# A change to a kernel

A Trainium2 kernel in Tile for eight cores. Each change is traced through the code before it is run; then its result is given, and at the end why.

## The inputs

From the reference program:

~~~python
D_MODEL = 1024
BATCH = 1
SEQ = 512
DEPTH = 2
D_FF = 2816
N_EVEN = (DEPTH + 1) // 2
N_ODD = DEPTH // 2
S5_WIDTH = D_MODEL // 2
S5_GROUP = 16
S5_GROUPS = S5_WIDTH // S5_GROUP
S5_STATE = 64
GLA_HEADS = 4
GLA_DK = D_MODEL // 4 // GLA_HEADS
GLA_DV = D_MODEL // 2 // GLA_HEADS
GLA_RANK = 16
GLA_GATE_NORM = 16.0
RET_HEADS = 8
RET_DK = D_MODEL // RET_HEADS
RET_DV = 2 * D_MODEL // RET_HEADS
ROPE_BASE = 10000.0
CHUNK = 64
EPS = 1e-6
AB_IN = S5_WIDTH + 2 * GLA_HEADS * GLA_DK + 2 * GLA_HEADS * GLA_DV + 2 * GLA_RANK
AB_OUT = S5_WIDTH + GLA_HEADS * GLA_DV
RET_IN = 2 * RET_HEADS * RET_DK + 2 * RET_HEADS * RET_DV
RET_OUT = RET_HEADS * RET_DV
kernel_name = 'hybrid_s5_gla_retention_macaron_encoder'
_first_inputs = setup_float32
_narrow_inputs = setup_float32
~~~

The reference program's inputs, by name, type and shape, before any split over the cores:

~~~text
x: bfloat16 [1, 512, 1024]
ffn1_norm: bfloat16 [2, 1024]
ffn1_w1: bfloat16 [2, 1024, 5632]
ffn1_w2: bfloat16 [2, 2816, 1024]
mix_norm: bfloat16 [2, 1024]
ffn2_norm: bfloat16 [2, 1024]
ffn2_w1: bfloat16 [2, 1024, 5632]
ffn2_w2: bfloat16 [2, 2816, 1024]
ab_w_in: bfloat16 [1, 1024, 2080]
s5_lambda_re: bfloat16 [1, 2, 32, 64]
s5_lambda_im: bfloat16 [1, 2, 32, 64]
s5_b_re: bfloat16 [1, 2, 32, 64, 16]
s5_b_im: bfloat16 [1, 2, 32, 64, 16]
s5_c_re: bfloat16 [1, 2, 32, 16, 64]
s5_c_im: bfloat16 [1, 2, 32, 16, 64]
s5_log_dt: bfloat16 [1, 2, 32]
s5_d: bfloat16 [1, 512]
s5_w_glu: bfloat16 [1, 512, 512]
gla_w_gk: bfloat16 [1, 2, 16, 256]
gla_b_gk: bfloat16 [1, 2, 256]
gla_norm: bfloat16 [1, 512]
ab_w_out: bfloat16 [1, 1024, 1024]
ret_w_in: bfloat16 [1, 1024, 6144]
ret_norm: bfloat16 [1, 2048]
ret_w_out: bfloat16 [1, 2048, 1024]
final_norm: bfloat16 [1024]
~~~

## The kernel

This version passes the check below. Parts that the changes do not touch are left out, as marked.

~~~python
import math
import numpy as np
import ml_dtypes
from concourse import mybir
import concourse.bass as bass
BF = mybir.dt.bfloat16
F32 = mybir.dt.float32
I32 = mybir.dt.int32
ACT = mybir.ActivationFunctionType
OP = mybir.AluOpType
GROUPS = [list(range(8))]
EPS = 1e-6
# ... lines 13 to 16 left out
N_KX = 10
# ... lines 18 to 29 left out
def _tables():
# ... lines 31 to 33 left out
    t["ident"] = bf(np.eye(128))
# ... lines 35 to 46 left out
    same = (j // 64) == (i // 64)
# ... lines 48 to 64 left out
    for h in range(8):
        d = np.where(ii >= jj, np.exp((ii - jj) * lg[h]), np.exp((jj - ii) * lg[7 - h])) * 128 ** -0.5
        dm.append(d.reshape(4, 128, 512).transpose(1, 0, 2).reshape(128, 2048))
    t["decay"] = bf(np.concatenate(dm, 0))
    return t
def kernel(tc, ins, outs):
    nc = tc.nc
    pid = nc.partition_id()
    V, S, T = nc.vector, nc.scalar, nc.tensor
    tabs = {k: nc.inline_tensor(v, name="tab_" + k) for k, v in _tables().items()}
    out = outs[0]
    with tc.sbuf_pool(name="cst", bufs=1) as cst, tc.sbuf_pool(name="wk", bufs=2) as wk, \
# ... lines 77 to 81 left out
        def Q(shape, dt=F32):
            return psm.tile(shape, dt, name="sm")
# ... lines 84 to 86 left out
        for hf in range(2):
            ld(xin[hf * 32:(hf + 1) * 32, :], ins["x"][0, bass.ds(pid * 32 + hf * 256, 32), :])
        ident = cst.tile([128, 128], BF, name="ident")
        ld(ident[:], tabs["ident"][:, :], S)
# ... lines 91 to 100 left out
        for nm in ("s5_lambda_re", "s5_lambda_im"):
            r = cst.tile([128, 2, 2], BF, name=nm)
            ld(r[:], ins[nm][0, :, :, :].rearrange("d (gp q) n -> (q n) d gp", q=2), nc.gpsimd)
            lam.append(r)
        kk = cst.tile([128, 2, 73], F32, name="c_kk")
        ld(kk[:], tabs["kk"][:, :].rearrange("p (d k) -> p d k", d=2), nc.gpsimd)
        S.preload_act_table_set("natural_log_exp_and_others")
        pieces = []
        def later(dst, src):
# ... lines 110 to 112 left out
            pieces.append((dst, src, n))
# ... lines 114 to 125 left out
        def take(n, gate=None):
            for _ in range(min(n, len(pieces))):
                pump(pieces[0][2] / 1024, gate)
        def load_to(t, gate):
            nm = t[:].tensor.name
            last = max([i for i, p in enumerate(pieces) if p[0].tensor.name == nm], default=-1)
            while last >= 0:
                last -= pump(1, gate)
# ... lines 134 to 150 left out
        ffw = [load_ffn(0, ins["ffn1_w1"], ins["ffn1_w2"], 0, 8)]
# ... lines 152 to 159 left out
        for nm in ("s5_c_re", "s5_c_im"):
# ... lines 161 to 163 left out
            cmat.append(r)
        bmat = []
        for nm in ("s5_b_re", "s5_b_im"):
# ... lines 167 to 169 left out
            bmat.append(r)
# ... lines 171 to 195 left out
        wglu = cst.tile([128, 8, 512], BF, name="wglu", tag="bigB")
        wab = cst.tile([128, 8, 1024], BF, name="wab", tag="bigA")
        for k in (0, 4):
            later(wglu[64:128, k:k + 4], ins["s5_w_glu"][0, k * 64:k * 64 + 256, :].rearrange("(r p) f -> p r f", p=64))
# ... lines 200 to 203 left out
        ffw.append(load_ffn(1, ins["ffn2_w1"], ins["ffn2_w2"], 0, 4))
        wro = [cst.tile([128, n, 1024], BF, name="wro%d" % k, tag=t) for k, (n, t) in enumerate(((8, "bigA"), (4, "bigB"), (4, "bigD")))]
        wro_k = lambda k: wro[0][:, k] if k < 8 else wro[k // 4 - 1][:, k % 4]
        def load_wro(k):
            w = wro[max(0, k // 4 - 1)]
# ... lines 209 to 212 left out
        ffw.append(load_ffn(2, ins["ffn1_w1"], ins["ffn1_w2"], 1, 4))
# ... lines 214 to 228 left out
        ffw.append(load_ffn(3, ins["ffn2_w1"], ins["ffn2_w2"], 1, 4))
        f3 = [pieces.pop(f3) for _ in range(len(pieces) - f3)]
# ... lines 231 to 236 left out
        def warm(n):
            w = Q([128, 512])
            for _ in range(n):
                T.matmul(w[:], wz[:, 0:128], wz[:], start=True, stop=True)
# ... lines 241 to 243 left out
        def s5_tables():
# ... lines 245 to 270 left out
            S.preload_act_table_set('silu_and_others')
# ... lines 272 to 373 left out
            wv = one.tile([128, 4, 2, 8, 16], BF, name='s5_wv', tag='s5_wv')
            tmp = [one.tile([128, 2, 9, 16], F32, name='s5_tp%d' % k, tag=('s5_tp0', 's5_tp1', 'qk1', 'Tb')[k]) for k in range(4)]
            GP = nc.gpsimd
            pt['wv'], pt['tmp'], pt['bbb'], pt['bb'] = wv, tmp, bbb, bb
# ... lines 378 to 394 left out
        def s5_inw():
            tmp, wv, bb = pt['tmp'], pt['wv'], pt['bb']
            t8 = [t[:, :, 0:8, :] for t in tmp]
            for d in range(2):
                gs = slice(2 * d, 2 * d + 2)
                pr, pi = powers(d, 7, -1, 8) if d == 0 else powers(d, 0, 8, 8)
                b0, b1 = (bb[:, q, gs, :].unsqueeze(2).to_broadcast([128, 2, 8, 16]) for q in range(2))
                for k, (x, y) in enumerate(((pr, b0), (pi, b1), (pr, b1), (pi, b0))):
                    V.tensor_tensor(t8[k], x, y, OP.mult)
                    yield 4
                V.tensor_tensor(wv[:, gs, 0], t8[0], t8[1], OP.subtract)
                yield 4
                V.tensor_tensor(wv[:, gs, 1], t8[2], t8[3], OP.add)
                yield 4
        def s5_cmat():
            need(*cmat)
            cps = Q([128, 2, 4, 16], BF)
            for q in range(2):
                for dg in range(4):
                    d, gp = divmod(dg, 2)
                    T.transpose(cps[:, q, dg, :], cmat[q][:, d, gp * 2:gp * 2 + 2, :].rearrange('p g n -> p (g n)'), ident[0:16, 0:16])
            cT = pt['cT'] = s5f('cT', [128, 3, 4, 16])
            V.tensor_copy(cT[:, 0:2], cps[:])
            V.tensor_scalar(cT[:, 2], cT[:, 1], -1.0, None, OP.mult)
            pt['CA'] = s5f('CA', [128, 4, 2, 9, 16], BF)
            for _ in s5_outw(nc.gpsimd, 1, [one.tile([128, 2, 9, 16], F32, name='s5_tq%d' % k, tag=t)
                                            for k, t in enumerate(('E0', 'E1', 'sp', 'qk0'))]):
                pass
        def s5_outw(E, d, tmp):
            gs, CA = slice(2 * d, 2 * d + 2), pt['CA']
            pr, pi = powers(d, 0, 9, 9) if d == 0 else powers(d, 8, -1, 9)
            c0, c1, cn = (pt['cT'][:, q, gs, :].unsqueeze(2).to_broadcast([128, 2, 9, 16]) for q in range(3))
            for k, (x, y) in enumerate(((pr, c0), (pi, c1), (pr, cn), (pi, c0))):
                E.tensor_tensor(tmp[k][:], x, y, OP.mult)
                yield 4
            for q in range(2):
                E.tensor_tensor(CA[:, gs, q], tmp[2 * q][:], tmp[2 * q + 1][:], OP.subtract)
                yield 4
# ... lines 433 to 443 stand in the diff
            need(dsk, zin)
# ... lines 445 to 464 stand in the diff
                        V.tensor_tensor(mid[:], halves[g2][:, :, 112:128], kv[:, g2, :, 112:128], OP.add)
                        yield
                        V.tensor_copy(kv[:, g2, :, 0:112], halves[g2][:, :, 0:112])
                        yield
                        for gp in range(2):
                            g = gp * 2 + g2
                            V.scalar_tensor_tensor(kx[:, g, 7, :], ident[0:16, 0:16], dsk[:, g:g + 1], mid[:, gp, :], OP.mult, OP.add)
                            yield
            yield
            tp = Q([128, 4, 128])
            for s in range(8):
                T.matmul(tp[:], zin[0:16, 0, 112 - 16 * s:240 - 16 * s], kx[:, :, 7 - s:15 - s, :].rearrange('p g t q -> p g (t q)'), start=s == 0, stop=s == 7)
            TG = f('TG', [128, 4, 128], BF)
            S.activation(TG[:], tp[:], ACT.Copy)
            yield
            pt['TG'] = TG
        def ab_consts():
            o = {
                "us": one.tile([97, 512], BF, name="us"), "sog": one.tile([64, 512], F32, name="sog", tag="sog"), "og": one.tile([64, 512], F32, name="og", tag="og"),
                "v": one.tile([128, 4, 128], BF, name="v_sb"), "ki": one.tile([128, 512], BF, name="ki", tag="ki"),
                "qd": one.tile([128, 2, 512], BF, name="qd"), "vz": one.tile([128, 2, 4, 128], BF, name="vz"), "dc": one.tile([128, 8], F32, name="dc"),
                "sm": one.tile([128, 2, 2, 2, 128], BF, name="sm"),
            }
            V.memset(o["us"][96:97, :], 1.0)
            V.memset(o["qd"][:], 0.0)
            V.memset(o["vz"][:], 0.0)
            return o
        def ab_consts2(o):
            for c0 in (160, 288):
                nc.gpsimd.tensor_copy(wa[:, :, c0 + 64:c0 + 128], wa[:, :, c0:c0 + 64])
            o["gn"] = one.tile([64, 1], F32, name="c_gn")
            nc.gpsimd.tensor_copy(o["gn"][:], gnr[:])
        def early():
            fl[0] = s5_tables()
            next(fl[0])
            return ab_consts()
        ones = cst.tile([128, 128], BF, name="ones")
        V.memset(ones[:], 1.0 / 1024)
        o_ab = early()
        xT = cst.tile([128, 2, 8, 32], F32, name="xT")
        xps = Q([128, 8, 64], BF)
        for c in range(8):
            T.transpose(xps[:, c, :], xin[:, c * 128:(c + 1) * 128], ident[0:64, 0:64])
        for hf in range(2):
            V.tensor_copy(xT[:, hf], xps[:, :, hf * 32:(hf + 1) * 32])
        gps = Q([128, 56], BF)
        T.transpose(gps[:], grow[:], ident[0:56, 0:56])
# ... lines 512 to 517 left out
        def fill(n):
            while fl[0] is not None and n > 0:
                c = next(fl[0], 0)
                if c == 0:
                    fl[0] = None
                n -= c or 2
        def rsqrt(E, dst, src, scale, tag, weave=0):
# ... lines 525 to 530 left out
            fill(weave)
            for a, b, d in ((-0.703952253, 1.6819141, y[:]), (-0.5, 1.5, dst)):
                E.tensor_tensor(t[:], y[:], y[:], OP.mult)
                fill(weave)
                if E is V:
                    E.scalar_tensor_tensor(t[:], t[:], a, m[:], OP.mult, OP.mult)
                    fill(weave)
                    E.scalar_tensor_tensor(d, t[:], b, y[:], OP.add, OP.mult)
                    fill(weave)
# ... lines 540 to 544 left out
        def bcast(dst, src, stream, before=None, **kw):
# ... lines 546 to 552 left out
        def nchain(hf, gi, update, E=V):
# ... lines 554 to 564 left out
            ms = Q([128, 32])
            for c in range(8):
                T.matmul(ms[:], ones[:], sq[:, c * 32:(c + 1) * 32], start=c == 0, stop=c == 7)
# ... lines 568 to 577 left out
        def chain(hf, gi, update, E=nc.gpsimd):
# ... lines 579 to 591 left out
            ms = Q([128, 32])
            for c in range(8):
                T.matmul(ms[:], ones[:], sq[:, c * 32:(c + 1) * 32], start=c == 0, stop=c == 7)
# ... lines 595 to 609 left out
        def project_out(hf, w, kts, rhs, evac):
# ... lines 611 to 613 left out
            def mm(mp, u, kt):
# ... lines 615 to 617 left out
                T.matmul(pss[mp][:, u, :], w[0:kts[kt], kt, m * 128:(m + 1) * 128], rhs[0:kts[kt], kt, :],
                         start=kt == 0, stop=kt == last)
            for mp in range(4):
                if mp == 0:
                    for m_ in (0, 1):
                        for kt in range(last):
                            mm(m_, 0, kt)
                for kt in range(last if mp < 2 else 0, last + 1):
                    mm(mp, 0, kt)
                for kt in range(last + 1):
                    mm(mp, 1, kt)
# ... lines 629 to 634 left out
        def ffn(hf, w, hook=None):
            w1, w2 = w
            need(w1)
            ev, rr = evs[hf], rrow(hf)
            hid = wk.tile([128, 3, 256], BF, name="hid%d" % hf, bufs=1)
            for mt, mn in enumerate((128, 128, 96)):
                ps = P([128, 2, 256])
                for u in range(2):
                    if hook and u:
                        hook(-1 - mt, g)
                    for c in range(8):
                        g = T.matmul(ps[0:mn, u, :], w1[:, c, u * DFF + mt * 128:u * DFF + mt * 128 + mn],
                                 ev[:, c, :, :], start=c == 0, stop=c == 7)
                tg = ps[:, 0, :]
                if rr is not None:
                    tgt = wk.tile([128, 256], F32, name="tg")
                    V.tensor_tensor(tgt[0:mn], tg[0:mn], rr[0:mn], OP.mult)
                    tg = tgt[:]
                sg = wk.tile([128, 256], F32, name="sg")
                up = ps[:, 1, :]
                fill(6)
                S.activation(sg[0:mn], tg[0:mn], ACT.Silu)
                if rr is not None:
                    upt = wk.tile([128, 256], F32, name="upt")
                    V.scalar_tensor_tensor(upt[0:mn], up[0:mn], 0.5, rr[0:mn], OP.mult, OP.mult)
                    up = upt[:]
                g = V.tensor_tensor(hid[0:mn, mt, :], sg[0:mn], up[0:mn], OP.mult)
                if hook:
                    hook(mt, g)
                fill(10)
                yield
            need(w2)
            def evac(mp, dst, src):
                for u in range(2):
                    if mp % 2 and u and w is not ffw[0]:
                        last[0] = V.tensor_copy(dst[:, u], src[:, u])
                    else:
                        S.activation(dst[:, u], src[:, u], ACT.Copy)
                fill(8)
                if hook:
                    hook(10 + mp, g)
            yield from project_out(hf, w2, (128, 128, 96), hid, evac)
        def upd_ffn(hf):
            def f():
                xv = xT[:, hf].rearrange("p c t -> p (c t)")
                V.tensor_tensor(xv, sss[hf][:].rearrange("p c t -> p (c t)"), xv, OP.add)
            return f
        def upd_half(hf):
            def f():
                xv = xT[:, hf].rearrange("p c t -> p (c t)")
                V.scalar_tensor_tensor(xv, sss[hf][:].rearrange("p c t -> p (c t)"), 0.5, xv, OP.mult, OP.add)
            return f
        def run(g, *others):
            n = 0
            for _ in g:
                for k, o in others:
                    if n >= k:
                        next(o, None)
                n += 1
        def drain(*gs):
# ... lines 695 to 701 stand in the diff
            U = one.tile([128, 4, 64], BF, name="U")
            a = one.tile([128, 2, 2, 2, 64], F32, name="s5c_a", tag="s5_ph")
            b = one.tile([128, 2, 2, 2, 64], F32, name="s5c_b", tag="s5_fs")
            dc, xs, SN = o["dc"], pt["xs"], pt["SN"]
            st = [{}, {}]
            cols = lambda hf: slice(hf * 256, hf * 256 + 256)
            def mm(hf, dst, c0, n):
                for c in range(8):
                    g = T.matmul(dst, wa[:, c, c0:c0 + n], evs[hf][:, c, :, :], start=c == 0, stop=c == 7)
                return g
            def p_us(hf):
                t = P([128, 256])
                mm(hf, t[0:96, :], 0, 96)
                return S.activation(o["us"][0:96, cols(hf)], t[0:96, :], ACT.Copy)
            def p_og(hf):
                t = st[hf]["o"] = P([128, 256])
                mm(hf, t[0:64, :], 96, 64)
            def e_og(hf):
                og = o["og"][:, cols(hf)]
                S.activation(og, st[hf]["o"][0:64, :], ACT.Copy)
                G.tensor_scalar(og, og, -80.0, None, OP.max)
            def p_z(hf):
                z = st[hf]["z"] = Q([128, 256])
                T.matmul(z[:], wgk[64:97, :], o["us"][64:97, cols(hf)], start=True, stop=True)
            def sig_act(hf):
                z = st[hf]["z"]
                sp = st[hf]["sp"] = one.tile([128, 256], F32, name="sp", tag="sp")
                S.activation(sp[:], z[:], ACT.Abs)
                S.activation(sp[:], sp[:], ACT.Exp, scale=-1.0)
                S.activation(sp[:], sp[:], ACT.Ln, bias=1.0)
            def logsig(hf):
                z, sp = st[hf]["z"], st[hf]["sp"]
                V.scalar_tensor_tensor(sp[:], z[:], 0.0, sp[:], OP.min, OP.subtract)
            def cumsum(hf):
                sp = st[hf]["sp"]
                Pc = one.tile([128, 256], F32, name="Pc%d" % hf)
                V.tensor_tensor_scan(Pc[0:64, :], scan0[0:64, 0:256], sp[0:64, :], 0.0, OP.mult, OP.add)
                yield
                V.tensor_tensor_scan(Pc[64:128, ::-1], scan0[64:128, 255::-1], sp[64:128, ::-1], 0.0, OP.mult, OP.add)
                E = st[hf]["E"] = one.tile([128, 2, 256], F32, name="E%d" % hf, tag="E%d" % hf)
                S.activation(E[:, 1, :], Pc[:], ACT.Exp, scale=-1.0 / 16)
                S.activation(E[:, 0, :], Pc[:], ACT.Exp, scale=1.0 / 16)
                S.activation(dc[0:64, hf * 4:hf * 4 + 4], Pc[0:64, 63::64], ACT.Exp, scale=1.0 / 16)
                S.activation(dc[64:128, 4 - hf * 4:8 - hf * 4], Pc[64:128, 192::-64], ACT.Exp, scale=1.0 / 16)
                yield
            def p_qk(hf):
                qk = st[hf]["qk"] = P([128, 2, 256])
                mm(hf, qk[:, 1, :], 288, 128)
                yield
                mm(hf, qk[:, 0, :], 160, 128)
                yield
            def p_v(hf):
                v_ps = P([128, 2, 128])
                for u in range(2):
                    for c in range(8):
                        T.matmul(v_ps[:, u, :], evs[hf][:, c, u * 4:u * 4 + 4, :].rearrange("p r t -> p (r t)"), wa[:, c, 416:544],
# ... lines 758 to 767 stand in the diff
                for d in range(2):
                    r = slice(d * 64, d * 64 + 64)
                    V.scalar_tensor_tensor(o["qd"][r, d, cols(hf)], qk[r, 0, :], 0.125, E[r, 0, :], OP.mult, OP.mult)
            def p_tr(hf):
                kt = P([128, 2, 128], BF)
                for u in range(2):
                    T.transpose(kt[:, u, :], o["ki"][:, hf * 256 + u * 128:hf * 256 + (u + 1) * 128], ident[:])
                kit = st[hf]["kit"] = one.tile([128, 2, 128], BF, name="kit%d" % hf)
                S.activation(kit[:], kt[:], ACT.Copy)
            def p_sc(hf):
                s_ps = st[hf]["s"] = P([128, 2, 2, 128])
                for u in range(2):
                    us_ = slice(hf * 256 + u * 128, hf * 256 + (u + 1) * 128)
                    for d in range(2):
                        T.matmul(s_ps[:, d, u, :], o["ki"][:, us_], o["qd"][:, d, us_], start=True, stop=True)
            def e_sc(hf):
                V.tensor_tensor(o["sm"][:, hf], st[hf]["s"][:], masks[:].unsqueeze(2).to_broadcast([128, 2, 2, 128]), OP.mult)
            def p_kv(hf):
                for c in range(hf * 4, hf * 4 + 4):
                    u = (c // 2) % 2
                    for d in range(2):
                        n = c if d == 0 else 7 - c
                        T.matmul(o["kv"][n // 4][d * 64:d * 64 + 64, n % 4, :], st[hf]["kit"][:, u, d * 64:d * 64 + 64],
                                 o["vz"][:, c % 2, c // 2, :], start=True, stop=True)
            def silu_og(hf):
                sg = one.tile([64, 256], F32, name="sg_%d" % hf, tag="qk%d" % hf)
                og = o["og"][:, cols(hf)]
                S.activation(sg[:], og, ACT.Exp, scale=-1.0)
                S.activation(sg[:], sg[:], ACT.Ln, bias=1.0)
                S.activation(sg[:], sg[:], ACT.Exp, scale=-1.0)
                G.tensor_tensor(o["sog"][:, cols(hf)], sg[:], og, OP.mult)
            def s_in_mm(hf):
                up = st[hf]["up"] = Q([128, 4, 32])
                us = o["us"][0:64, cols(hf)].rearrange("p (c s) -> p s c", s=8)
                for g in range(4):
                    for s in range(8):
                        T.matmul(up[:, g, :], zin[:, g, 112 - 16 * s:240 - 16 * s], us[:, s, :], start=s == 0, stop=s == 7)
            def s_in_ev(hf):
                V.tensor_copy(U[:, :, hf * 32:hf * 32 + 32], st[hf]["up"][:])
# ... lines 807 to 809 left out
            def s_vp(hf):
                vp = st[hf]["vp"] = Q([128, 2, 2, 2, 32])
                for d in range(2):
                    for gp in range(2):
                        for q in range(2):
                            for g2 in range(2):
                                T.matmul(vp[g2 * 64:g2 * 64 + 64, d, q, gp, :], pt["WV"][:, d * 2 + gp, q, g2 * 64:g2 * 64 + 64],
                                         U[:, gp * 2 + g2, hf * 32:hf * 32 + 32], start=True, stop=True)
            def s_rot(hf):
                vp, h = st[hf]["vp"], slice(hf * 32, hf * 32 + 32)
# ... lines 820 to 837 left out
            def s_yp(g2):
                rows = slice(g2 * 64, g2 * 64 + 64)
                yp = Q([128, 2, 64])
                for gp in range(2):
                    g = gp * 2 + g2
                    T.matmul(yp[:, gp, :], pt["TG"][:, g, :], U[:, g, :], start=True, stop=False)
                    for d in range(2):
                        k0 = 1 - d
                        for q in range(2):
                            T.matmul(yp[:, gp, :], pt["CA"][rows, d * 2 + gp, q, k0:k0 + 8, :].rearrange("p k q -> p (k q)"),
                                     xs[rows, d, q, gp, 2 * d:2 * d + 64], start=False, stop=d == 1 and q == 1)
                S.activation(Y[:].rearrange("p (gp g2) c -> p g2 gp c", g2=2)[:, g2], yp[:], ACT.Copy)
            yt_ = []
            def s_out_mm():
                yt = P([128, 512])
                yt_.append(yt)
                for s in range(8):
                    for g in range(4):
                        T.matmul(yt[64:128, :].rearrange("p (c s) -> p s c", s=8)[:, s, :], zout[:, s, 48 - 16 * g:112 - 16 * g],
                                 Y[:, g, :], start=g == 0, stop=g == 3)
            def s_out_ev():
                yt = yt_[0]
                for hf in range(2):
                    S.activation(snd[64:128, :, hf, :], yt[64:128, hf * 256:(hf + 1) * 256].rearrange("p (s t) -> p s t", s=8),
                                 ACT.Gelu_apprx_tanh)
            p_us(0)
            S.preload_act_table_set("natural_log_exp_and_others")
            p_og(0)
            p_z(0)
            sig_act(0)
            s_in(0)
            qk0 = p_qk(0)
            next(qk0)
            next(pend)
            logsig(0)
            cu = cumsum(0)
            next(cu)
            next(pend)
# ... lines 876 to 893 stand in the diff
            e_og(1)
            s_in(1)
# ... lines 896 to 907 stand in the diff
            p_tr(1)
# ... lines 909 to 914 stand in the diff
                kv = o["kv"][n // 4][:, n % 4, :]
                if n == 0:
                    V.tensor_copy(Ust[:, 0, :], kv)
                else:
                    V.scalar_tensor_tensor(Ust[:, n, :], Ust[:, n - 1, :], dc[:, n - 1:n], kv, OP.mult, OP.add)
                S.activation(Tb[:, n + 1, :], Ust[:, n, :], ACT.Copy, scale=dc[:, n:n + 1])
            s_scan()
            state(0)
            state(1)
            e_sc(1)
            s_xs()
            o_ps = [P([128, 256]), Q([128, 256])]
            for tt in range(4):
# ... lines 928 to 941 stand in the diff
                for d in range(2):
                    n = c if d == 0 else 7 - c
                    if n:
# ... lines 945 to 950 stand in the diff
                V.scalar_tensor_tensor(snd[0:64, :, 1 - hf, :], o_ps[1 - hf][0:64].rearrange("p (s t) -> p s t", t=32), o["gn"][:],
                                       o["sog"][:, cols(1 - hf)].rearrange("p (s t) -> p s t", t=32), OP.mult, OP.mult)
            rcv = one.tile([128, 8, 64], BF, name="rcv", tag="rcv")
# ... lines 954 to 960 stand in the diff
            for hf in range(2):
                S.activation(snr[:, :, hf, :], ln[:, cols(hf)].rearrange("p (s t) -> p s t", t=32), ACT.Exp, scale=-0.5)
# ... lines 963 to 969 stand in the diff
            rc2 = one.tile([128, 8, 64], BF, name="rc2", tag="rc2")
            for q in range(2):
# ... lines 972 to 979 stand in the diff
                V.scalar_tensor_tensor(rc2[64:128, rs_], th[64:128, rs_], 1.0, rcv[64:128, rs_], OP.add, OP.mult)
            for q in range(2):
                for m in range(8):
                    for r in range(q * 4, q * 4 + 4):
                        T.matmul(xo[:, m, :], wab[:, r, m * 128:(m + 1) * 128], rc2[:, r, :],
                                 start=q == 0 and m == 0 and r == 0, stop=r == 7, skip_group_check=True)
            def upd(hf):
                return lambda: V.scalar_tensor_tensor(xT[:, hf], xo[:, :, hf * 32:(hf + 1) * 32], 0.5, xT[:, hf], OP.mult, OP.add)
            return upd
        def mixer_ret(pend):
            need(wr, cosT, sinT, dec, rnr)
            G = nc.gpsimd
            qk = one.tile([128, 2, 512], BF, name="qkr", tag="Tb")
            v_sb = one.tile([128, 4, 256], BF, name="rv", tag="E0")
            sog = wk.tile([128, 2, 2, 256], F32, name="rsog", tag="part0", bufs=1)
            stb = one.tile([128, 4, 512], BF, name="rst", tag="Ust")
            rn = one.tile([128, 2], F32, name="rn")
            G.tensor_copy(rn[:], rnr[:])
            lo, hi = slice(0, 64), slice(64, 128)
            def proj(hf):
                cs_ = slice(hf * 256, (hf + 1) * 256)
                ev, rr = evs[hf], rrow(hf)
                rb = rr.unsqueeze(1).to_broadcast([128, 2, 256])
                def mm(dst, c0):
                    for u in range(2):
                        for c in range(8):
                            g = T.matmul(dst[:, u, :], wr[:, c, c0 + u * 128:c0 + (u + 1) * 128], ev[:, c, :, :],
                                     start=c == 0, stop=c == 7)
                    return g
                ps, og = P([128, 2, 256]), P([128, 2, 256])
                g = mm(ps, 0)
                if hf:
                    take(2, g)
                a = one.tile([128, 2, 256], F32, name="rota", tag="s5_ph")
                b = one.tile([128, 2, 256], F32, name="rotb", tag="s5_fs")
                tr = lambda t, r: t[r, cs_].unsqueeze(1).to_broadcast([r.stop - r.start, 2, 256])
                V.tensor_tensor(b[hi], ps[lo], tr(sinT, lo), OP.mult)
                V.tensor_tensor(a[:], ps[:], tr(cosT, slice(0, 128)), OP.mult)
                V.tensor_tensor(b[lo], ps[hi], tr(sinT, hi), OP.mult)
# ... lines 1019 to 1024 left out
                rt_ps = Q([128, 2])
                for u in range(2):
                    T.matmul(rt_ps[:, u:u + 1], rr[0:1, u * 128:(u + 1) * 128], one11[:], start=True, stop=True)
                rt = wk.tile([128, 2], F32, name="rrt")
                S.activation(rt[:], rt_ps[:], ACT.Copy)
                oc = one.tile([128, 2, 256], F32, name="roc", tag="s5_wv")
                S.activation(oc[:], og[:], ACT.Copy)
                pv = P([128, 2, 256])
                for u in range(2):
                    for c in range(8):
                        T.matmul(pv[:, u, :], ev[:, c, u * 4:u * 4 + 4, :].rearrange("p r t -> p (r t)"), wr[:, c, 256:512],
                                 start=c == 0, stop=c == 7)
                for u in range(2):
                    S.activation(v_sb[:, hf * 2 + u, :], pv[:, u, :], ACT.Copy, scale=rt[:, u:u + 1])
# ... lines 1039 to 1043 left out
            def scores(jt, i0):
                sps = P([128, 256])
                T.matmul(sps[:], qk[:, 1, jt * 128:(jt + 1) * 128], qk[:, 0, i0:i0 + 256], start=True, stop=True)
                V.tensor_tensor(stb[:, jt, i0:i0 + 256], sps[:], dec[:, jt, i0:i0 + 256], OP.mult)
            gA, gB = proj(0), proj(1)
            next(gA)
            next(gA)
            next(pend)
            scores(0, 0)
            scores(1, 0)
            drain(pend)
            next(gA)
            next(gB)
            next(gB)
            next(gB)
            scores(2, 0)
            scores(3, 0)
            snd, rcv, xo = [None, None], [None, None], [None, None]
            def out(hf):
                ops = P([128, 2, 256])
                for vt in range(2):
                    for jt in range(4):
                        T.matmul(ops[:, vt, :], v_sb[:, jt, vt * 128:(vt + 1) * 128], stb[:, jt, hf * 256:hf * 256 + 256],
                                 start=jt == 0, stop=jt == 3)
                if hf == 0:
                    S.preload_act_table_set("natural_log_exp_and_others")
# ... lines 1070 to 1077 left out
                for vt in range(2):
                    T.matmul(ms[:], ones[:], sq[:, vt, :], start=vt == 0, stop=vt == 1)
# ... lines 1080 to 1083 left out
                rc = one.tile([128, 8, 64], BF, name="rrcv%d" % hf, tag=("rcv", "ki")[hf])
# ... lines 1085 to 1087 left out
                rcv[hf] = rc
                yield
            def w_out(hf, m0, m1):
                if xo[hf] is None:
                    xo[hf] = P([128, 8, 32])
                for m in range(m0, m1):
                    for k in range(16):
                        g = T.matmul(xo[hf][:, m, :], wro_k(k)[:, m * 128:(m + 1) * 128],
                                 rcv[hf][:, k // 2, (k % 2) * 32:(k % 2) * 32 + 32], start=k == 0, stop=k == 15)
# ... lines 1097 to 1100 left out
            next(oA)
            next(oA)
            next(oB)
            next(oA)
            warm(4)
            next(oB)
            warm(WR)
            next(oB)
            need(*wro)
            S.preload_act_table_set("silu_and_others")
            upd = lambda hf: (lambda: V.tensor_tensor(xT[:, hf], xT[:, hf], xo[hf][:], OP.add))
# ... lines 1112 to 1114 left out
            cA = chain(0, 5, upd(0), V)
            next(cA)
            w_out(1, 0, 4)
            drain(cA)
            w_out(1, 4, 8)
            cB = chain(1, 5, upd(1), V)
            next(cB)
            return cB
        AT = 1
        def chains(gi, upd):
            for hf in range(2):
                c = chain(hf, gi, upd(hf))
                next(c)
                yield c
        hs, sqs = [], []
        ms = Q([128, 2, 32])
        for hf in range(2):
            sq = wk.tile([128, 256], BF, name="sq")
            S.activation(sq[:], xT[:, hf].rearrange("p c t -> p (c t)"), ACT.Square)
            for c in range(8):
                T.matmul(ms[:, hf, :], ones[:], sq[:, c * 32:(c + 1) * 32], start=c == 0, stop=c == 7)
            xg = wk.tile([128, 8, 32], F32, name="xupd")
            V.tensor_tensor(xg[:], xT[:, hf], gain[:, 0:8].unsqueeze(2).to_broadcast([128, 8, 32]), OP.mult)
            hs.append(xg)
        warm(7)
        r0 = wk.tile([128, 2, 32], F32, name="rn_r2", bufs=1)
        S.activation(r0[:], ms[:], ACT.Ln, bias=eps[:])
        S.activation(r0[:], r0[:], ACT.Exp, scale=-0.5)
        for hf in range(2):
            h = wk.tile([128, 8, 32], BF, name="hn%d" % hf, bufs=1)
            ev = wk.tile([128, 8, 8, 32], BF, name="ev%d" % hf, bufs=1)
            evs[hf] = ev
            g = V.tensor_tensor(h[:], hs[hf][:], r0[:, hf].unsqueeze(1).to_broadcast([128, 8, 32]), OP.mult)
            bcast(ev[:], h[:], "AB"[hf], None, repeat="R p c t -> S p c R t")
        take(n_small, g)
        fill(NF)
        def hook00(mt, g):
            if mt == -1:
                load_to(scan0, g)
            if mt == 0:
                s5_cmat()
        def at(ks):
# ... lines 1157 to 1173 stand in the diff
            if pend:
                drain(pend)
# ... lines 1176 to 1186 stand in the diff
        drain(*cs)
        pend = pair(1, 1)
        pend = pair(2, 3, pend, lastE=(V,))
        pend = mixer_ret(pend)
        def final(hf):
            h = wk.tile([128, 8, 32], BF, name="hn%d" % hf, bufs=1)
            hv = h[:].rearrange("p c t -> p (c t)")
            V.tensor_tensor(hv, sss[hf][:].rearrange("p c t -> p (c t)"), xT[:, hf].rearrange("p c t -> p (c t)"), OP.add)
            sq = wk.tile([128, 256], BF, name="sq")
            S.activation(sq[:], hv, ACT.Square)
            yield
            fp = Q([128, 2, 128], BF)
            for c in range(8):
                T.transpose(fp[c // 2 * 32:c // 2 * 32 + 32, c % 2, :], h[:, c, :], ident[:])
            ms = Q([128, 1])
            for q in range(4):
                for c in range(8):
                    T.matmul(ms[q * 32:(q + 1) * 32], sq[:, c * 32:(c + 1) * 32], ones[:, 0:1], start=c == 0, stop=c == 7)
            r = wk.tile([128, 1], F32, name="rfin")
            if hf:
                S.activation(r[:], ms[:], ACT.Ln, bias=eps[:])
                S.activation(r[:], r[:], ACT.Exp, scale=-0.5)
            else:
                rsqrt(V, r[:], ms[:], 1.0, "f")
            fs = wk.tile([128, 256], BF, name="fs%d" % hf, bufs=1)
            V.scalar_tensor_tensor(fs[:], fp[:].rearrange("p a b -> p (a b)"), r[:], gfin[:], OP.mult, OP.mult)
            fin = wk.tile([128, 8, 256], BF, name="fin%d" % hf, bufs=1)
            bcast(fin[:], fs[:], "AB"[hf], repeat="R p f -> S p R f")
            outs_.append((hf, fin))
            yield
        def store(gate=None):
            hf, fin = outs_.pop(0)
            for q in range(4):
                d = (nc.sync, S)[q % 2].dma_start(out=out[0, hf * 256:(hf + 1) * 256, q * 256:(q + 1) * 256].rearrange("(r p) d -> p r d", p=32),
                                      in_=fin[q * 32:(q + 1) * 32])
                if gate is not None:
# ... lines 1223 to 1226 left out
        run(ffn(0, ffw[3], hooks.get((3, 0))), (0, pend))
        f0 = final(0)
        g = ffn(1, ffw[3])
        for k in range(7):
            next(g)
            if k in (0, 2):
                next(f0)
        store(last[0])
        S.preload_act_table_set("natural_log_exp_and_others")
        drain(final(1))
        store()
        dbg(5)
~~~

## The check

Each version is built for the chip and then run in the instruction-level simulator with its race detector on. The run must end, and the outputs must be finite and agree with the reference within bounds. A version can fail by a data race, a semaphore race, a deadlock, NaN or inf, wrong values, a read of memory that it has not written, or a refusal by the build. The simulator fills memory that was never written with NaN and refuses most reads of bytes that still belong to an earlier tile. Tile gives a tile its slot at its first write; tiles of one tag take their slots in the order in which the code first writes them, while other ready work may be reordered; a deadlock over slots is found when the kernel is built.

## Change 1, to the kernel above

~~~diff
--- before.py
+++ after.py
@@ -433,11 +433,11 @@
         def s5_turn():
             wv = pt['wv']
             WV = s5f('WV', [128, 4, 2, 128], BF)
+            ps = Q([128, 4, 2, 128], BF)
             for dg in range(4):
-                ps = Q([128, 2, 128], BF)
                 for q in range(2):
-                    T.transpose(ps[:, q, :], wv[:, dg, q].rearrange('p s q -> p (s q)'), ident[:])
-                S.activation(WV[:, dg], ps[:], ACT.Copy)
+                    T.transpose(ps[:, dg, q, :], wv[:, dg, q].rearrange('p s q -> p (s q)'), ident[:])
+            S.activation(WV[:], ps[:], ACT.Copy)
             pt['WV'] = WV
         def s5_kernel():
             f, CA, bbb = s5f, pt['CA'], pt['bbb']
@@ -445,20 +445,20 @@
             kx = f('kx', [16, 4, 15, 16], BF)
             kps = []
             for d in range(2):
-                halves = []
+                both = Q([16, 2, 2, 128])
+                halves = [both[:, g2] for g2 in range(2)]
                 for g2 in range(2):
-                    kp = Q([16, 2, 128])
+                    kp = halves[g2]
                     rows = slice(g2 * 64, g2 * 64 + 64)
                     k0 = 0 if d == 0 else 1
                     for gp in range(2):
                         for q in range(2):
                             T.matmul(kp[:, gp, :], bbb[rows, q, d * 2 + gp, :], CA[rows, d * 2 + gp, q, k0:k0 + 8, :].rearrange('p k q -> p (k q)'), start=q == 0, stop=q == 1)
-                    halves.append(kp)
                 kps.append(halves)
                 kv = kx[:].rearrange('p (gp g2) t q -> p g2 gp (t q)', g2=2)
                 for g2 in range(2):
                     if d == 0:
-                        V.tensor_copy(kv[:, g2, :, 112:240], halves[g2][:])
+                        V.tensor_copy(kv[:, g2, :, 112:240], halves[g2])
                         yield
                     else:
                         mid = f('mid%d' % g2, [16, 2, 16])
@@ -695,7 +695,7 @@
             for g in gs:
                 for _ in g:
                     pass
-        def mixer_ab(o, pend, ker):
+        def mixer_ab(o, pend):
             need(wa, wgk, gnr, zout, masks, scan0)
             G = nc.gpsimd
             snd = one.tile([128, 8, 2, 32], BF, name="snd", tag="snd")
@@ -758,10 +758,11 @@
                                  start=c == 0, stop=c == 7)
                 st[hf]["v"] = v_ps
             def e_v(hf):
-                S.activation(o["v"][:, hf * 2:hf * 2 + 2, :], st[hf]["v"][:], ACT.Copy)
+                g = S.activation(o["v"][:, hf * 2:hf * 2 + 2, :], st[hf]["v"][:], ACT.Copy)
                 for u in range(2):
                     r = slice(u * 64, u * 64 + 64)
                     G.tensor_copy(o["vz"][r, u, hf * 2:hf * 2 + 2, :], o["v"][r, hf * 2:hf * 2 + 2, :])
+                return g
             def kiqd(hf):
                 qk, E = st[hf]["qk"], st[hf]["E"]
                 V.tensor_tensor(o["ki"][:, cols(hf)], qk[:, 1, :], E[:, 1, :], OP.mult)
@@ -876,18 +877,20 @@
             next(qk0)
             next(cu)
             p_v(0)
-            e_v(0)
+            s5_turn()
+            g = e_v(0)
+            load_to(ffw[1][1], g)
             kiqd(0)
-            drain(ker)
+            ker = s5_kernel()
+            for _ in range(N_KX):
+                next(ker)
             s_vp(0)
             e_og(0)
             p_tr(0)
             p_sc(0)
             s_rot(0)
             e_sc(0)
-            silu_og(0)
-            g = p_us(1)
-            load_to(wro[2], g)
+            p_us(1)
             p_og(1)
             p_z(1)
             sig_act(1)
@@ -896,12 +899,14 @@
             logsig(1)
             cu = cumsum(1)
             next(cu)
+            silu_og(0)
             next(cu)
             p_v(1)
             e_v(1)
+            s_vp(1)
             drain(p_qk(1))
-            s_vp(1)
             s_rot(1)
+            drain(ker)
             o["kv"] = [P([128, 4, 128]) for _ in range(2)]
             p_kv(0)
             kiqd(1)
@@ -909,6 +914,7 @@
             p_sc(1)
             p_kv(1)
             silu_og(1)
+            S.preload_act_table_set("gelu_apprx_tanh_and_others")
             Ust = one.tile([128, 8, 128], F32, name="Ust", tag="Ust")
             Tb = one.tile([128, 8, 128], BF, name="Tb", tag="Tb")
             def state(n):
@@ -928,14 +934,11 @@
                 for d in range(2):
                     T.matmul(o_ps[tt // 2][:, tt % 2 * 128:tt % 2 * 128 + 128], o["v"][:, tt, :], o["sm"][:, tt // 2, d, tt % 2, :],
                              start=tt % 2 == 0 and d == 0, stop=False, skip_group_check=True)
-            for n in (2, 3):
+            state(2)
+            s_yp(0)
+            s_yp(1)
+            for n in (3, 4, 5, 6):
                 state(n)
-            s_yp(0)
-            state(4)
-            s_yp(1)
-            state(5)
-            state(6)
-            S.preload_act_table_set("gelu_apprx_tanh_and_others")
             s_out_mm()
             for c in (3, 4, 2, 5, 1, 6, 0, 7):
                 q_ = slice(c * 64, c * 64 + 64)
@@ -945,6 +948,7 @@
                         T.matmul(o_ps[c // 4][:, c % 4 * 64:c % 4 * 64 + 64], Tb[:, n, :], o["qd"][:, d, q_], start=False,
                                  stop=d == 1 or c == 7, skip_group_check=True)
             s_out_ev()
+            S.preload_act_table_set("natural_log_exp_and_others")
             sq = one.tile([128, 512], BF, name="gsq", tag="E1")
             for hf in range(2):
                 S.activation(sq[:, cols(hf)], o_ps[hf][:], ACT.Square)
@@ -954,7 +958,6 @@
             bcast(rcv[:], snd[:].rearrange("p s h t -> p s (h t)"), "A", rearrange="R p S f -> S p R f")
             m_ps = P([128, 512])
             T.matmul(m_ps[:], ones[:], sq[:], start=True, stop=True)
-            S.preload_act_table_set("natural_log_exp_and_others")
             ln = one.tile([64, 512], F32, name="gln", tag="E0")
             S.activation(ln[:], m_ps[0:64, :], ACT.Ln, scale=8.0, bias=eps[0:64])
             snr = one.tile([64, 8, 2, 32], F32, name="snr", tag="sp")
@@ -963,7 +966,7 @@
             rcr = one.tile([64, 8, 64], F32, name="rcr", tag="E0")
             bcast(rcr[:], snr[:].rearrange("p s h t -> p s (h t)"), "C", rearrange="R p S f -> S p R f")
             need(wglu, wab)
-            warm(5)
+            warm(2)
             S.preload_act_table_set("silu_and_others")
             gl_ps, xo = P([128, 8, 64]), P([128, 8, 64])
             th = one.tile([128, 8, 64], F32, name="gth", tag="gth")
@@ -972,8 +975,10 @@
                 rs_ = slice(q * 4, q * 4 + 4)
                 for rp in range(q * 4, q * 4 + 4):
                     for r in range(8):
-                        T.matmul(gl_ps[64:128, rp, :], wglu[64:128, r, rp * 64:(rp + 1) * 64], rcv[64:128, r, :],
-                                 start=r == 0, stop=r == 7)
+                        g = T.matmul(gl_ps[64:128, rp, :], wglu[64:128, r, rp * 64:(rp + 1) * 64], rcv[64:128, r, :],
+                                     start=r == 0, stop=r == 7)
+                        if rp == 0 and r == 0:
+                            load_to(wro[2], g)
                 S.activation(th[64:128, rs_], gl_ps[64:128, rs_], ACT.Tanh, scale=0.5)
                 if q:
                     V.scalar_tensor_tensor(rc2[0:64], rcv[0:64], 2.0, rcr[:], OP.mult, OP.mult)
@@ -1157,17 +1162,9 @@
             def f(mt, g):
                 take(ks.get(mt, 0), g)
             return f
-        ker = []
         def hook01(mt, g):
             if mt == 0:
                 ab_consts2(o_ab)
-            if mt == 10:
-                s5_turn()
-            if mt == 12:
-                fill(1000)
-                ker.append(s5_kernel())
-                for _ in range(N_KX):
-                    next(ker[0])
         hooks = {(0, 0): hook00, (0, 1): hook01, (1, 0): at({-1: 8}), (1, 1): at({0: 2, 1: 1}), (2, 0): at({0: 3, 1: 1}), (2, 1): at({0: 3, 1:1}), (3, 0): at({0: 3})}
         def pair(i, gi, pend=None, chain=chain, upd=upd_ffn, lastE=()):
             run(ffn(0, ffw[i], hooks.get((i, 0))), *([(AT, pend)] if pend else []))
@@ -1176,11 +1173,12 @@
             if gi is None:
                 return
             cA = chain(0, gi, upd(0))
-            run(ffn(1, ffw[i], hooks.get((i, 1))), (AT, cA))
+            run(ffn(1, ffw[i], hooks.get((i, 1))), (AT if i else 2, cA))
             drain(cA)
             return chain(1, gi, upd(1), *lastE)
         pend = pair(0, 2, None, nchain, upd_half, (S,))
-        upd = mixer_ab(o_ab, pend, ker[0])
+        fill(1000)
+        upd = mixer_ab(o_ab, pend)
         cs = [chain(hf, 4, upd(hf), V) for hf in range(2)]
         next(cs[0])
         next(cs[1])
~~~

### Trace

1. The hunks, in order.
 - `s5_turn`: four `Q([128, 2, 128], BF)` tiles become one `Q([128, 4, 2, 128], BF)`, with one ACT copy into `WV`.
 - `s5_kernel`: two `Q([16, 2, 128])` tiles per `d` become one `both = Q([16, 2, 2, 128])`. `halves[g2]` is now the view `both[:, g2]`.
 - `mixer_ab` loses the parameter `ker`, and `e_v` returns its ACT instruction.
 - `s5_turn()` and the first `N_KX` steps of the kernel generator move into `mixer_ab`. `load_to(ffw[1][1], g)` is new, and `load_to(wro[2], g)` leaves.
 - `silu_og(0)`, `s_vp(1)` and `drain(ker)` move later or earlier. The gelu and ln/exp table preloads move.
 - `s_yp(0)` and `s_yp(1)` come directly after `state(2)`.
 - `warm(5)` becomes `warm(2)`, and `load_to(wro[2], g)` moves into the `gl_ps` loop.
 - `hook01` shrinks. `run` takes `(AT if i else 2, cA)`. `fill(1000)` stands before `mixer_ab`.

2. `s5_turn`, size and pairing. The tile takes 4 * 2 * 128 * 2 = 2048 bytes, exactly one bank. Transpose `dg=0,q=0` covers bytes 0 to 255, `dg=2,q=0` covers 1024 to 1279, and `dg=3,q=1` covers 1792 to 2047. Each run is 128 elements from a 4-byte boundary, so every pair fills an aligned word. Does a later transpose spoil an earlier one by clearing bits? A clear touches bits and not data, and nothing accumulates here. All use the full 128-row contraction. The one copy has matching shapes `[128, 4, 2, 128]`, so this closes.

3. `s5_kernel`, size and indices. `both` takes 2 * 2 * 128 * 4 = 2048 bytes per partition, one bank. `both[:, 0]` is bytes 0 to 1023 and `both[:, 1]` is 1024 to 2047. `kp[:, gp, :]` and `halves[g2][:, :, 112:128]` index a `[16, 2, 128]` view correctly, and `V.tensor_copy(..., halves[g2])` now passes the view itself. Shapes close.

4. `s5_kernel`, flags. Issue order for `d=0` is (g2,gp,q) = (0,0,0) start, (0,0,1) stop, (0,1,0) start, (0,1,1) stop, (1,0,0) start, (1,0,1) stop, (1,1,0) start, (1,1,1) stop. If these ran strictly one after another, each group would be finished before the next `start` clears the bank's bits. The flags are sound under that assumption.

5. Does that assumption hold? The operands are `bbb[rows, q, d * 2 + gp, :]` and `CA[rows, ...]` with `rows = slice(g2 * 64, g2 * 64 + 64)`.
 - For `g2=0` the contraction uses SBUF partitions 0 to 63, array rows 0 to 63.
 - For `g2=1` it uses partitions 64 to 127, array rows 64 to 127.
 - Both write output partitions 0 to 15, quadrant 0.
 Trip (0,1,1) writes bytes 512 to 1023 of the bank from the lower row tile. The next, (1,0,0), writes bytes 1024 to 1535 of the same bank from the upper row tile. No instruction stands between them, and neither reads the other's output.

6. What orders that pair? The Trainium skill's PSUM page says different row tiles may not access one PSUM bank at the same time, and that software must keep them apart. It reports two such writes into one bank and quadrant as raising `PSUM_COLLISION`, at 4 or more fp32 columns. Here each matmul has 128 columns. The skill's TensorE page (Part 3) says matmuls at different row positions run concurrently, with starts about 4 ns apart. Their pc order in start and end does not keep their streams apart. Two TensorE instructions in one tensor get queue order only from Tile, which does not suffice across row tiles. The addresses differ, yet a collision goes by bank and quadrant. Before the change, each `g2` had its own `kp = Q([16, 2, 128])`, and two live tiles never share a bank. The merged tile removes that separation. This is a fault. The same pair recurs for `d=1`, again at (0,1,1) to (1,0,0).

7. Other banks with partial rows, as a comparison. `s_yp(g2)` uses `CA[rows, ...]` but takes a fresh `yp` per `g2`; its `TG` matmul uses all rows and therefore overlaps either row tile. `s_vp` and `p_kv` contract over all 128 rows and split output partitions, which are column tiles. `gl_ps` uses rows 64 to 127 throughout. `project_out` uses 0 to 127 or 0 to 95, which overlap. Only `both` mixes disjoint row tiles in one bank.

8. The generator count. For `d=0` there are 2 yields. For `d=1` each `g2` yields after the add, the copy and two `scalar_tensor_tensor`, 4 each, 8 in all. 2 + 8 = 10 = `N_KX`. Ten `next` calls complete `kx` except for the `tp` stage. `drain(ker)` then issues `tp` and sets `pt['TG']`, before `s_yp(0)` reads it. Closed.

9. Producers of moved reads. `wv` comes from `s5_inw`, and `CA` for `d=1` from `s5_cmat` in `hook00`; the remaining filler is exhausted by `fill(1000)` before `mixer_ab`. `pt['WV']` is set by `s5_turn()` before `s_vp(0)`. Could `a` or `b` (tags `s5_ph`, `s5_fs`) replace something the kernel still needs? They come in `s_rot(0)`, after the ten steps, so the last `bbb` and `CA` reads of `s5_kernel` are already written. Tags behind `s5f` and `bbb` are left out, so clashes with `sp`, `E0` or `ki` cannot be examined.

10. PSUM slots. The Q tiles are now one for `s5_turn`, one per `d` for `both`, then `vp`. Each has its reader issued before much follows: `both` of `d=1` is last read in the ten steps, `vp(0)` in `s_rot(0)`, `vp(1)` in `s_rot(1)`, before `tp`. The change asks for fewer Q slots than before. Pool depths are left out, but no new holding cycle shows.

11. Weight loads. `e_v` returns the ACT instruction used as a gate. `load_to(wro[2], g)` fires only at `rp == 0 and r == 0`, once, since `q=1` starts at `rp=4`. It comes later than before, after `need(wglu, wab)`. The order of the pieces is left out; both loads take a prefix of the same list and the second ends where the old one did. The slot of `ffw[1][1]` is not printed.

12. ACT tables. After the gelu preload come `Copy` activations and then `Gelu_apprx_tanh`; the ln/exp preload follows `s_out_ev()` and precedes `Square` and `Ln`. The skill's ScalarE page calls copy a filler in every set. `silu_og(1)` stands before the gelu preload. Closed. `warm(2)` only changes activity.

13. `run` with 2 for `i == 0`: `cA` advances from the third trip on. It works on `hf=0` while `ffn(1)` reads `evs[1]`. Moving `s_yp` after `state(2)` still leaves it behind `s_xs()`. Closed.

14. Weighing. One fault stands: `both` places adjacent, unordered matmuls of array rows 0 to 63 and 64 to 127 in one bank and quadrant. It needs no rare schedule, since the two are neighbours on the PE queue. It falls in the first pass of `s5_kernel`, ahead of anything that uses its values. The forecast is a PSUM bank conflict. The remaining doubt is whether the check models row-tile concurrency, and the unseen tags.

Verdict before the run: it fails with a data race (chance of passing: 17 in 100).

### Result

The version failed with a data race.

~~~text
concourse.bass_interp.WorkerRaceCondition: Worker process crashed during simulation: 1 (exit code 1), 2 (exit code 1), 3 (exit code 1), 4 (exit code 1), 5 (exit code 1), 6 (exit code 1), 7 (exit code 1), 8 (exit code 1)
Worker 1 raised bass_rust.PsumBankConflict: PSUM bank conflict (core 0): PE WRITE(sm_841) and the earlier PE WRITE(sm_841) both use PSUM bank 5, partitions 0-31, and nothing orders them: the earlier instruction is PE instruction #586 and engine PE is only synchronized with PE instructions through #482. PSUM collision: two Tensor Engine matmuls from different row tiles (stationary operands at SBUF partitions 0 and 64, tiling mode 64x32) write the same PSUM bank quadrant (partitions 0-15 and 0-15) without ordering. The PE array runs different row tiles of one tiling mode concurrently; on trn2 th [cut]
Prior Instruction I-845 :  PE Matmult out=[dt.float32@sm_841_set+128:[[512, 16], [1, 128]]] in=[dt.bfloat16@s5_CA_374_set+432:[[1152, 64], [1, 128]], dt.bfloat16@s5_bbb_452_set+80:[[128, 64], [1, 16]]] start_tensor_calc=False stop_tensor_calc=True tile_size=(64, 32) tile_position=(0, 0) ldweights=False  layer=timed_kernel
Current Instruction I-846 :  PE Matmult out=[dt.float32@sm_841_set+256:[[512, 16], [1, 128]]] in=[dt.bfloat16@s5_CA_374_set+73728:[[1152, 64], [1, 128]], dt.bfloat16@s5_bbb_452_set+8192:[[128, 64], [1, 16]]] start_tensor_calc=True stop_tensor_calc=False tile_size=(64, 32) tile_position=(64, 0) ldweights=False  layer=timed_kernel
Prior Instruction Traceback:
File "kernel.py", line 1181, in kernel
upd = mixer_ab(o_ab, pend)
File "kernel.py", line 886, in mixer_ab
next(ker)
File "kernel.py", line 456, in s5_kernel
T.matmul(kp[:, gp, :], bbb[rows, q, d * 2 + gp, :], CA[rows, d * 2 + gp, q, k0:k0 + 8, :].rearrange('p k q -> p (k q)'), start=q == 0, st
~~~

## Trying a fix

Steps 5 and 6 found this fault. In the message, I-845 is trip (0,1,1) for d=0, offset 128 and tile_position (0, 0); I-846 is (1,0,0), offset 256 and (64, 0). Both write sm_841, the merged `both`, in bank 5. Each `g2` needs its own tile.

~~~diff
--- before.py
+++ after.py
@@ -446,6 +446,5 @@
             kps = []
             for d in range(2):
-                both = Q([16, 2, 2, 128])
-                halves = [both[:, g2] for g2 in range(2)]
+                halves = [Q([16, 2, 128]) for _ in range(2)]
                 for g2 in range(2):
                     kp = halves[g2]
@@ -459,5 +458,5 @@
                 for g2 in range(2):
                     if d == 0:
-                        V.tensor_copy(kv[:, g2, :, 112:240], halves[g2])
+                        V.tensor_copy(kv[:, g2, :, 112:240], halves[g2][:])
                         yield
                     else:
~~~

Array rows 0 to 63 and 64 to 127 now write separate live PSUM tiles, hence separate banks. Each tile keeps one row position, and the copy takes its full view. The kernel asks for four small tiles instead of two, as it did before the change. The readers come within the ten steps, so a holding cycle is unlikely. What remains is a fault behind this one, in the moved loads or in tags that are left out. Chance of passing: 82 in 100.

The patched version passed the check.

The run confirms that separate tiles per `g2` cure the fault in the simulator; the patched version was not run on a chip. It gives up the merged `both` tile, so each `d` again takes two small PSUM tiles. The merged tile in `s5_turn`, the moved loads and the new order of calls stay, though no run tested any of them alone. The printed code shows no other place to mend.

## Why change 1 failed

The deciding rule is in the message and in the Trainium skill's PSUM page: TensorE queue order does not keep different row tiles of one tiling mode apart in one bank and quadrant, so software must. Before the change, a separate `kp = Q([16, 2, 128])` per `g2` gave each row tile its own bank. A chip would be harmed too: the page reports error 1004 at 4 or more fp32 columns. This kernel was not run on a chip.

The trace in hindsight. The forecast was right, and for the real cause. Steps 5 and 6 decided it: step 5 found the exact pair, and step 6 gave the row-tile rule.

The run settles the doubt in step 14 about whether the check models row-tile concurrency: it does. The patched version keeps the moved loads, table preloads and tags, so in the simulator the open points of steps 9 to 11 do no harm. Those points rested on left-out lines: the tags behind `s5f`, the pool depths and the order of `pieces`. Step 10's list of Q tiles was also incomplete: the tiles `z` of `p_z(1)` and `up` of `s_in_mm(1)` are Q tiles too, and they come between `vp(0)` and `vp(1)`.

To carry over. When PSUM tiles are merged, list the SBUF partitions of the stationary operands of every matmul that now shares the bank. If two matmuls come from different row tiles of one tiling mode and write the same quadrant with only queue order between them, they are not safe, even on disjoint columns.
